# A change to a kernel

A Trainium2 kernel in Tile. Each change is traced through the code before it is run; then its result is given, and at the end why.

## The inputs

From the reference program:

~~~python
D_MODEL = 1024
BATCH = 1
SEQ = 512
DEPTH = 1
MIX_WIDTH = D_MODEL
RET_HEADS = 4
RET_DK = MIX_WIDTH // (2 * RET_HEADS)
RET_DV = MIX_WIDTH // (2 * RET_HEADS)
RET_WIDTH = RET_HEADS * RET_DV
RET_CHUNK = 128
DIFF_HEADS = 4
DIFF_DQK = MIX_WIDTH // (4 * DIFF_HEADS)
DIFF_DV = 2 * DIFF_DQK
DIFF_WIDTH = DIFF_HEADS * DIFF_DV
Q_BLOCK = 128
IN_SPLITS = [RET_HEADS * RET_DK, RET_HEADS * RET_DK, RET_WIDTH, RET_WIDTH,
             DIFF_HEADS * 2 * DIFF_DQK, DIFF_HEADS * 2 * DIFF_DQK, DIFF_WIDTH]
IN_COLS = sum(IN_SPLITS)
IN_OFFSETS = [int(o) for o in np.cumsum(IN_SPLITS)[:-1]]
PEER_HEADS = 8
PEER_TOPK = 16
N_KEYS = 128
N_EXPERTS = N_KEYS * N_KEYS
PEER_DQ = 256
PEER_TOKEN_BLOCK = 128
RMS_EPS = 1e-6
NEG_INF = -1e30
CHUNK = 64
EPS = 1e-6
N_HEADS_A = 8
N_KV_A = 2
HEAD_DIM = 64
ROT_DIM = HEAD_DIM // 4
ROPE_THETA = 500000.0
N_IDX_HEADS = 8
IDX_DIM = 32
IDX_ROT_DIM = IDX_DIM // 4
TOPK_MAX = 256
WIDTH_A = N_HEADS_A * HEAD_DIM
N_POOL_GROUPS = 4
def setup_inputs(seed=0):
    out = dict(first_inputs(seed))
    for name, value in second_inputs(seed + 1).items():
        if name != "x":
            out[name + "_2"] = value
    return out
def setup_inputs(seed=0):
    import zlib
    import numpy as np
    out = dict(_drawn_inputs(seed))
    spreads = {}
    factors = {'diff_lambda': 6.481,
     'diff_subln_g': 3.642,
     'norm_ffn_g': 3.312,
     'norm_g_2': 5.734,
     'merge_bias_2': 8.0,
     'q_norm_g_2': 8.0,
     'k_norm_g_2': 8.0}
    for name, (base, spread) in spreads.items():
        noise = np.random.default_rng([zlib.crc32(name.encode()), seed]).standard_normal(out[name].shape)
        drawn = base * np.exp(spread * noise) if base else spread * noise
        out[name] = __import__('jax').numpy.asarray(drawn.astype(out[name].dtype))
    for name, factor in factors.items():
        out[name] = (out[name] * factor).astype(out[name].dtype)
    return out
~~~

## The kernel

This version passes the check below. Parts that the changes do not touch are left out, as marked.

~~~python
from contextlib import ExitStack
import numpy as np
import concourse.bass as bass
import concourse.tile as tile
from concourse import mybir
F32 = mybir.dt.float32
F32R = mybir.dt.float32r
BF16 = mybir.dt.bfloat16
F16 = mybir.dt.float16
I32 = mybir.dt.int32
U32 = mybir.dt.uint32
AF = mybir.ActivationFunctionType
OP = mybir.AluOpType
AX = mybir.AxisListType
P = 128
D = 1024
T = 512
NT = T // P
EPS = 1e-6
NEG = -1e30
GONE = -3e38
TWO_PI = 2.0 * np.pi
LI = 0.8 - 0.6 * float(np.exp(-0.0))
def shape_constants():
# ... lines 25 to 36 left out
    parts["row"] = np.tile(np.arange(float(P)), (P, 1))
    half = r // 64
    parts["blk"] = np.where(half[None, :] <= half[:, None], 0.0, NEG)
    parts["iota"] = np.tile(np.arange(16.0), (P, 1))
    fa = np.float32(500000.0) ** (-np.arange(8, dtype=np.float32) / np.float32(8))
    fi = np.float32(500000.0) ** (-np.arange(4, dtype=np.float32) / np.float32(4))
    parts["freq"] = np.tile(np.concatenate([fa, fi]).astype(np.float32), (P, 1))
    cnt = np.stack([1.0 / np.minimum(np.arange(16) + 1, w) for w in (2, 4, 8, 16)])
    parts["icnt"] = np.tile(cnt.reshape(1, -1), (P, 1))
    at, out = {}, []
    n = 0
    for k, v in parts.items():
        v = np.asarray(v, np.float32)
        at[k] = (n, v.shape[1])
        n += v.shape[1]
        out.append(v)
    return np.ascontiguousarray(np.concatenate(out, axis=1)), at
def bcast_rows(ap, n):
    return bass.AP(tensor=ap.tensor, offset=ap.offset, ap=[[0, P], [1, n]])
class Net:
    def __init__(self, tc, ctx, a, const_at, dbg=None):
# ... lines 58 to 61 left out
        pool = lambda name, bufs=1, **k: ctx.enter_context(tc.tile_pool(name=name, bufs=bufs, **k))
# ... lines 63 to 66 left out
        self.ident = self.const(self.keep, "ident")
        self.xs, self.ei, self.gw, self.s = {}, {}, {}, {}
        self.xd = [self.dram.tile([P, D], F32, name=f"xd{t}") for t in range(NT)]
        self.xnd = {t: self.dram.tile([P, D], F32, name=f"xnd{t}") for t in GATHER}
        self.half = self.keep.tile([P, 16], F32, name="half")
        nc.gpsimd.memset(self.half, -0.5)
        self.picks, self.act = {}, {}
        self.turn = 0
        self.whole = True
        self.last = None
    def behind(self):
        return self.tc.issue_after(self.last.ins) if self.last else ExitStack()
    def load(self, pool, ts, src):
        for t in ts:
            xt = pool.tile([P, D], F32, name=f"x{t % 3}")
            self.nc.sync.dma_start(xt, src(t))
            self.xs[t] = xt
    def const(self, pool, name, **k):
        o, n = self.const_at[name]
        t = pool.tile([P, n], F32, name="c_" + name, **k)
        self.nc.sync.dma_start(t, self.a["consts"][:, o:o + n])
        return t
    def row(self, pool, ap, n, name, **k):
        t = pool.tile([P, n], F32, name=name, **k)
        self.nc.sync.dma_start(t, bcast_rows(ap, n))
        return t
    def show(self, name, ap, idx=None):
        if name in self.dbg:
            o = self.a["dbg_" + name]
            self.nc.sync.dma_start(o if idx is None else o[idx], ap)
    def acc(self):
        return self.ps.tile([P, 512], F32, name="acc", bufs=4)
    def sc(self):
        return self.ps.tile([P, 512], F32, name="sc", bufs=2)
    def sa(self, i):
        return self.acc() if i % 2 else self.sc()
    def tr(self):
        return self.ps.tile([P, 4, P], F32, name="tr", bufs=2)
    def split(self, hi, lo, src, eng=None):
        self.nc.scalar.activation(hi, src, AF.Copy)
        (eng or self.nc.vector).tensor_tensor(lo, src, hi.bitcast(F32), OP.subtract)
    def rstd(self, ss, n, width):
        nc = self.nc
        ms = self.wk.tile([P, 16], F32, name="ms", bufs=3)
        nc.vector.tensor_scalar(ms[:, :n], ss, 1.0 / width, EPS, op0=OP.mult, op1=OP.add)
        r = self.wk.tile([P, 16], F32, name="rstd", bufs=3)
        self.root = nc.gpsimd.tensor_tensor(r[:, :n], ms[:, :n], self.half[:, :n], OP.pow)
        return r
    def norm(self, out, x, g, scratch=None):
        nc = self.nc
        ss = self.wk.tile([P, 1], F32, name="ss", bufs=3)
        nc.scalar.activation(out if scratch is None else scratch, x, AF.Square, accum_out=ss)
        r = self.rstd(ss, 1, D)
        nc.vector.scalar_tensor_tensor(out, x, r[:, :1], g, op0=OP.mult, op1=OP.mult)
    def tsplit(self, hl, src, k0, i, bank=None, whole=None):
        nc = self.nc
        for j in range(0, src.shape[1] // P, 4):
# ... lines 124 to 127 left out
            if len(hl) == 1:
                nc.scalar.activation(hl[0][at], p, AF.Copy)
            else:
                self.split(hl[0][at], hl[1][at], p)
            if whole is not None:
                nc.scalar.activation(whole[:, j:j + 4, :], p, AF.Copy)
    def pair(self, n):
        if n == 1 and self.whole:
            if self.lone:
                return self.tp.tile([P, 8, P], F32, name="Tone"),
            return self.tp.tile([P, 8, P], F32, name="Thi", padded_shape=[P, 8, self.tpn * P]),
        hi = self.tp.tile([P, 8, n * P], F32R, name="Thi", padded_shape=[P, 8, self.tpn * P])
        lo = self.tp.tile([P, 8, n * P], F32R, name="Tlo", padded_shape=[P, 8, self.tpn * P])
        return hi, lo
    def weights(self, w, c0, n, nk, whole=False):
        nc = self.nc
        v = lambda b: b[:, :2 * n].rearrange("p (a n) -> p a n", a=2)
        for kk in range(0, nk, 2):
            self.turn += 1
            if whole and self.turn % 3:
                raw = v(self.ws.tile([P, D], F32R, name=("whi", "wlo")[self.turn % 3 - 1], bufs=3)).bitcast(F32)
            else:
                raw = v(self.wr.tile([P, D], F32, name="raw", bufs=self.nraw))
            self.loaded = nc.sync.dma_start(raw, w[kk * P:(kk + 2) * P, c0:c0 + n].rearrange("(a p) n -> p a n", p=P))
            parts = [raw]
            if not whole:
                parts = [v(self.ws.tile([P, D], F32R, name=x, bufs=3)) for x in ("whi", "wlo")]
                self.split(*parts, raw, nc.gpsimd if self.turn % self.lo_of[1] < self.lo_of[0] else None)
            for i in range(2):
                yield kk + i, [x[:, i, :] for x in parts]
    @staticmethod
    def passes(x, w):
        if len(x) == 1:
            return [(x[0], w[0])]
        return [(x[0], w[0]), (x[0], w[1]), (x[1], w[0])]
    def proj(self, hl, w, c0, n, nk, ntile, evac, k0=0):
        ps = [self.acc() for _ in range(ntile)]
        for k, parts in self.weights(w, c0, n, nk, len(hl) == 1):
            for i in range(ntile):
                ws = self.passes([x[:, k0 + k, i * P:(i + 1) * P] for x in hl], parts)
                for q, (x, y) in enumerate(ws):
                    self.nc.tensor.matmul(ps[i][:, :n], x, y, start=k == 0 and q == 0,
                                          stop=k == nk - 1 and q == len(ws) - 1)
        for i in range(ntile):
            evac(i, ps[i][:, :n])
    def projT(self, hl, w, c0, ntile, dst, scales, pool):
        nc = self.nc
        ncol = ntile * P
        if ntile == 1 and len(hl) == 2:
            def evac(i, p):
                t = pool.tile([P, 512], F32, name="once", bufs=OB, padded_shape=[P, 640])
                nc.scalar.activation(t, p, AF.Copy)
                q = self.tr()
                for c in range(4):
                    nc.tensor.transpose(q[:, c, :], t[:, c * P:(c + 1) * P], self.ident)
                if len(set(scales)) == 1:
                    nc.scalar.activation(dst, q, AF.Copy, scale=scales[0])
                else:
                    for c in range(4):
                        nc.scalar.activation(dst[:, c, :], q[:, c, :], AF.Copy, scale=scales[c])
            self.proj(hl, w, c0, 512, 8, 1, evac)
            return
        ps = [self.acc() for _ in range(4)]
        for k, parts in self.weights(w, c0, 512, 8, len(hl) == 1):
            for c in range(4):
                ws = self.passes([x[:, c * P:(c + 1) * P] for x in parts], [x[:, k, :] for x in hl])
                for q, (x, y) in enumerate(ws):
                    nc.tensor.matmul(ps[c][:, :ncol], x, y, start=k == 0 and q == 0, stop=k == 7 and q == len(ws) - 1)
        for c in range(4):
            nc.scalar.activation(dst[:, c, :], ps[c][:, :ncol], AF.Copy, scale=scales[c])
    def mixer_setup(self, pool):
        nc, a = self.nc, self.a
        self.b1 = pool
        self.rkT = pool.tile([P, 4, T], F32, name="rkT")
        self.dkT = pool.tile([P, 4, T], F32, name="dkT")
        self.rv = pool.tile([P, NT, 512], F32, name="rv")
        self.dv = pool.tile([P, NT, 512], F32, name="dv")
# ... lines 205 to 207 left out
        lam = pool.tile([P, 4], F32, name="lam")
        with self.tc.tile_pool(name="lp", bufs=1) as lpp:
            lp = self.row(lpp, a["diff_lambda"], 256, "lp")
            scr = lpp.tile([P, 64], F32, name="scr")
# ... lines 212 to 220 left out
    def masks(self):
        self.rmask, self.abias = self.const(self.b1, "ret"), self.const(self.b1, "ali")
    def mixer(self, ts):
# ... lines 224 to 229 left out
        hl = self.pair(n)
# ... lines 231 to 233 left out
        for i, t in enumerate(ts):
            h = self.hn.tile([P, D], F32, name="h")
            self.norm(h, self.xs[t], g)
            self.tsplit(hl, h, 0, i)
        if t0 == 0:
            self.masks()
        with tc.tile_pool(name="mq", bufs=1) as mq, tc.tile_pool(name="mw", bufs=2) as mw:
            dqT = mq.tile([P, 4, n * P], F32, name="dqT")
            mix = mq.tile([P, n, D], F32, name="mixed")
            def put(dst, i0=0, f=AF.Copy):
                return lambda i, p: nc.scalar.activation(dst[:, i0 + i, :], p, f)
            if t0:
                self.lo_of = LO2F
            self.projT(hl, w, 2560, n, self.dkT[:, :, cols], [1.0] * 4, self.hn)
            self.lead = self.loaded
            if t0 and LO2N == 1:
                self.lo_of = LO2
            self.proj(hl, w, 3072, 512, 8, n, put(self.dv, t0))
            if t0 and LO2N == 2:
                self.lo_of = LO2
            self.projT(hl, w, 2048, n, dqT, [64 ** -0.5 / s for s in slopes], mw)
            if MARK == 1: self.last = self.last or self.loaded
            soft, heads = {}, {}
            def front(i, t, h):
                w_ = (t + 1) * P
                pe = []
                sm = mw.tile([P, 2], F32, name="sm", bufs=DEEP + 2)
# ... lines 261 to 265 left out
                r = mw.tile([P, 3], F32, name="rc", bufs=DEEP + 2)
# ... lines 267 to 270 left out
            def back(i, t, h):
                if h == 0:
                    heads[0] = mw.tile([P, 512], F32, name="heads", bufs=1)
                e, r = soft.pop((i, h))
                aT = self.transposed(mw, e, t + 1)
                o = self.tr()[:, 0, :]
                for j in range(t + 1):
                    nc.tensor.matmul(o, aT[:, j, :], self.dv[:, j, h * P:(h + 1) * P], start=j == 0, stop=j == t)
                nc.scalar.activation(heads[0][:, h * P:(h + 1) * P], o, AF.Copy, scale=r)
                if h == 3:
                    self.headnorm(heads[0], lambda h: self.gs, mix[:, i, 512:1024])
# ... lines 282 to 284 left out
            qT = mq.tile([P, 4, n * P], F32, name="rqT")
            sg = mq.tile([P, n, 512], F32, name="sg")
# ... lines 287 to 294 left out
            for i, t in enumerate(ts):
# ... lines 296 to 298 left out
                for h in range(4):
                    s = self.sa(h)
                    for j in range(t + 1):
                        nc.tensor.matmul(s[:, j * P:(j + 1) * P], self.rkT[:, h, j * P:(j + 1) * P], qT[:, h, qs],
                                         start=True, stop=True)
                    pt = mw.tile([P, w_], F32, name="PT", padded_shape=[P, T])
# ... lines 305 to 311 left out
            for c in (0, 512):
                def add(i, p):
                    x = self.xs[ts[i]][:, c:c + 512]
                    nc.vector.tensor_tensor(x, p, x, OP.add)
                self.proj(hl, self.a["w_out"][0], c, 512, 8, n, add)
            for t in ts:
                self.show("x1", self.xs[t], slice(t * P, (t + 1) * P))
    def expo(self, pool, s, bias, n, sm, name, scale=1.0, bufs=2):
        nc = self.nc
        e = pool.tile([P, n], F32, name=name, padded_shape=[P, T], bufs=bufs)
        mx = pool.tile([P, 1], F32, name="mx", bufs=4)
        nc.vector.tensor_tensor_reduce(e, s, bias, -scale, -GONE, OP.add, OP.min, accum_out=mx)
        nc.scalar.activation(e, e, AF.Exp, bias=mx, scale=-1.0, accum_out=sm)
        return e
    def transposed(self, pool, src, n):
        nc = self.nc
        p = self.tr()
        for j in range(n):
            nc.tensor.transpose(p[:, j, :], src[:, j * P:(j + 1) * P], self.ident)
        t = pool.tile([P, n, P], F32, name="aT", padded_shape=[P, 4, P])
        nc.scalar.activation(t, p[:, :n, :], AF.Copy)
        return t
    def headnorm(self, o, scale, dst):
        nc = self.nc
        ss = self.wk.tile([P, 4], F32, name="hss", bufs=3)
        for h in range(4):
            s = slice(h * P, (h + 1) * P)
            nc.scalar.activation(dst[:, s], o[:, s], AF.Square, accum_out=ss[:, h:h + 1])
        r = self.rstd(ss, 4, P)
        for h in range(4):
            s = slice(h * P, (h + 1) * P)
            nc.vector.scalar_tensor_tensor(dst[:, s], o[:, s], r[:, h:h + 1], scale(h), op0=OP.mult, op1=OP.mult)
    def top16(self, lists):
        nc = self.nc
        for r in (slice(0, 8), slice(8, 16)):
            for v, ix, src in lists:
                nc.vector.max(v[:, r], src)
            for v, ix, src in lists:
                nc.vector.max_index(ix[:, r], v[:, r], src)
            if r.start == 0:
                for v, ix, src in lists:
                    nc.vector.match_replace(src, v[:, r], src, GONE)
    def select_setup(self, pool):
        nc = self.nc
        iota = self.const(pool, "iota")
        self.iota = self.keep.tile([P, 16], BF16, name="iotab")
        nc.vector.tensor_copy(self.iota, iota)
        self.skT = pool.tile([P, 16, P], F32, name="skT")
        for j in range(0, 16, 4):
            sk = self.skT[:, j:j + 4, :]
            with self.tc.issue_after(self.lead.ins):
                nc.sync.dma_start(sk, self.a["peer_subkeys"][0, j // 2:j // 2 + 2].rearrange("h p k d -> k (h p) d"))
            p = self.tr()
# ... lines 365 to 367 left out
    def scores(self, ts, sp, sw):
        nc, a, tc = self.nc, self.a, self.tc
        n = len(ts)
        hl = self.pair(n)
        with self.behind():
            g = self.row(sw, a["norm_ffn_g"], D, "grow", bufs=1)
        for i, t in enumerate(ts):
            xn = sw.tile([P, D], F32, name="xnt")
            self.norm(xn, self.xs[t], g)
            o = DENSE.index(t) * P if t in DENSE else None
            self.tsplit(hl, xn, 0, i, whole=None if o is None else self.xw[:, :, o:o + P])
            if t in GATHER:
                nc.sync.dma_start(self.xnd[t], xn)
            nc.sync.dma_start(self.xd[t], self.xs[t])
        self.normed = self.root.ins
        for t in ts:
            st = sp.tile([P, 16, P], F32, name=f"s{t}", bufs=1)
            self.s[t] = st
        for b in range(4):
            qT = sw.tile([P, 4, n * P], F32, name="pqT")
            self.projT(hl, a["peer_wq"][0], b * 512, n, qT, [1.0] * 4, sw)
            for i, t in enumerate(ts):
# ... lines 390 to 393 left out
                nc.scalar.activation(self.s[t][:, 4 * b:4 * b + 4, :].rearrange("p a b -> p (a b)"), p, AF.Copy)
        return hl
    def select(self, t, sw, idx, parts=1):
        nc = self.nc
        n = 8 // parts
        flat = lambda x: x.rearrange("p a b -> p (a b)")
        dense = t not in GATHER
        eng = [nc.gpsimd if t and c in SPOOL else nc.vector for c in "abcdefgh"]
        if not dense:
            ei, gws = self.picks[t]
            self.ei[t], self.gw[t] = ei, flat(gws)
        for part in range(parts):
            h0 = part * n
            full, f3 = [P, n, 16, 16], [P, n, 16]
            v = sw.tile([P, n, 2, 16], F32, name="v")
            ix = sw.tile([P, n, 2, 16], U32, name="ix")
            self.top16([(v[:, h, q, :], ix[:, h, q, :], self.s[t][:, 2 * (h0 + h) + q, :])
                        for h in range(n) for q in range(2)])
            cand = sw.tile([P, n, 136], F32, name="cand", bufs=1)
# ... lines 413 to 417 left out
            cv = sw.tile(f3, F32, name="cv")
            ci = sw.tile(f3, U32, name="ci")
            self.top16([(cv[:, h, :], ci[:, h, :], cand[:, h]) for h in range(n)])
            ixb = sw.tile([P, n, 2, 16], BF16, name="ixb", bufs=1)
            eng[2].tensor_copy(ixb, ix)
            cu = sw.tile([P, 3, n, 16], U32, name="cu", bufs=1)
# ... lines 424 to 426 left out
            cf = sw.tile([P, 3, n, 16], F32, name="cf", bufs=1)
            nc.vector.tensor_copy(cf, cu)
            ab = sw.tile([P, 2, n, 16], BF16, name="ab", bufs=1)
            d = sw.tile(f3, F32, name="d", bufs=1)
# ... lines 431 to 434 left out
            fnd = sw.tile([P, 3, n, 16], F32, name="fnd", bufs=2)
            for q in range(2):
                oh = sw.tile(full, BF16, name="oh", bufs=1)
# ... lines 438 to 442 left out
                nc.vector.tensor_tensor(fnd[:, q], oh[:, :, :, 0], oh[:, :, :, 1], OP.add)
            gw = fnd[:, 2] if dense else gws[:, h0:h0 + n]
            sm = sw.tile([P, n], F32, name="gsm")
            eng[7].tensor_tensor(gw, cv, cv[:, :, 0:1].to_broadcast(f3), OP.subtract)
# ... lines 447 to 450 left out
            if not dense:
                nc.vector.scalar_tensor_tensor(ei[:, h0 * 16:(h0 + n) * 16], flat(fnd[:, 0]), 128.0, flat(fnd[:, 1]),
                                               op0=OP.mult, op1=OP.add)
        if dense:
            self.show("gw", flat(gw), slice(t * P, (t + 1) * P))
            p = self.wide()
            for j in range(3):
                self.picked = nc.tensor.transpose(p[:, j, :], flat(fnd[:, j]), self.ident).ins
            o = DENSE.index(t) * P
            nc.scalar.activation(idx[:, 0:2, o:o + P], p[:, 0:2, :], AF.Copy)
            nc.scalar.activation(self.gk[:, o:o + P], p[:, 2, :], AF.Copy)
    def room(self, t, pool):
        self.picks[t] = pool.tile([P, P], I32, name=f"ei{t}"), pool.tile([P, 8, 16], F32, name=f"gw{t}")
        self.act[t] = pool.tile([P, P], F32, name=f"act{t}")
    def gather(self, t, hold):
        nc, a = self.nc, self.a
        ei, gw = self.ei[t], self.gw[t]
        act = self.act[t]
        pause = self.normed if t == 0 else None
        xn = self.ga.tile([P, D], F32, name="gx", bufs=1)
        nc.sync.dma_start(xn, self.xnd[t])
        for k in range(P):
            r = self.fetch(a["peer_u"][0], ei, k, self.mark if k >= hold else pause if k >= PAUSE else None)
            nc.vector.scalar_tensor_tensor(r, r, 1.0, xn, op0=OP.mult, op1=OP.mult, accum_out=act[:, k:k + 1])
        nc.scalar.activation(act, act, AF.Gelu)
        nc.vector.tensor_tensor(act, act, gw, OP.mult)
        x = self.ga.tile([P, D], F32, name="gx", bufs=1)
        nc.sync.dma_start(x, self.xd[t])
        for k in range(P):
            r = self.fetch(a["peer_v"][0], ei, k, self.mark if P + k >= hold else pause)
            nc.vector.scalar_tensor_tensor(x, r, act[:, k:k + 1], x, op0=OP.mult, op1=OP.add)
        if t == GATHER[-1]:
            self.xs = {t: x}
        else:
            nc.sync.dma_start(self.xd[t], x)
    def fetch(self, src, ei, k, hold):
        r = self.ga.tile([P, D], F32, name="rows", bufs=ROWS)
        with self.tc.issue_after(hold) if hold else ExitStack():
            self.nc.gpsimd.indirect_dma_start(out=r, out_offset=None, in_=src,
                                              in_offset=bass.IndirectOffsetOnAxis(ap=ei[:, k:k + 1], axis=0))
        return r
    def spread(self, idx, sa, sb, gb):
        nc = self.nc
        full = [P, P, 4]
        cr = gb.tile([P, 4, P], F32, name="A", bufs=AB)[:, 0, :]
        o, _ = self.const_at["row"]
        nc.sync.dma_start(cr, self.a["consts"][:, o:o + P])
        row4 = gb.tile(full, F16, name="row4", bufs=1)
        nc.scalar.activation(row4, cr[:, :, None].to_broadcast(full), AF.Copy)
        for t in range(0, sa.shape[2], 4):
            p = self.acc()
            E1 = gb.tile(full, F16, name="E1", bufs=AB)
            E2 = gb.tile([P, 4, P], F32, name="E2", bufs=AB)
            A = gb.tile([P, 4, P], F32, name="A", bufs=AB)
            nc.vector.tensor_tensor(E1, row4, idx[:, 0, None, t:t + 4].to_broadcast(full), OP.is_equal)
            nc.vector.tensor_tensor(E2, row4.rearrange("p a t -> p t a"),
                                    idx[:, 1, t:t + 4, None].to_broadcast(E2.shape), OP.is_equal)
            for i in range(4):
                nc.scalar.activation(A[:, i, :], E1[:, :, i], AF.Copy, scale=self.gk[:, t + i:t + i + 1])
            for i in range(4):
                nc.tensor.matmul(p[:, i * P:(i + 1) * P], E2[:, i, :], A[:, i, :], start=True, stop=True)
            g = p.rearrange("p (t a) -> p a t", t=4)
            d = sa[:, 0:EARLY, t:t + 4]
            nc.vector.tensor_tensor(d, g[:, 0:EARLY, :], d, OP.mult)
            nc.vector.tensor_copy(sa[:, EARLY:, t:t + 4], g[:, EARLY:SA, :])
            if t % 8:
                nc.vector.tensor_copy(sb[:, :, t:t + 4], g[:, SA:, :])
            else:
                nc.scalar.activation(sb[:, :, t:t + 4], g[:, SA:, :], AF.Copy)
            if t == HOLD:
                self.sb_last = sb[:, 0, t:t + 1]
                self.hold(gb)
    def wide(self):
        return self.ps.tile([P, 4, P], F32, name="acc", bufs=4)
    def up(self, e, hl, nt, dst, pool, half, bank=None):
        nc = self.nc
        u = self.st.tile([P, D], F32, name="raw", bufs=RAW)
        self.lastu = nc.sync.dma_start(u, self.a["peer_u"][0, e * P:(e + 1) * P, :])
        h = self.sc()
        for f in range(2):
            uT = [pool.tile([P, 4, P], x.dtype, name="uT", bufs=half) for x in hl]
            self.tsplit(uT, u[:, f * 512:(f + 1) * 512], 0, 0, bank)
            for k in range(4):
                ps = self.passes([x[:, k, :] for x in uT], [x[:, 4 * f + k, 0:nt] for x in hl])
                for q, (x, y) in enumerate(ps):
                    nc.tensor.matmul(h[:, :nt], x, y, start=f == k == q == 0, stop=f == 1 and k == 3 and q == len(ps) - 1)
        nc.scalar.activation(dst, h[:, :nt], AF.Gelu)
    def hold(self, gb):
        t = gb.tile([P, 1], F32, name="held")
        self.mark = self.nc.gpsimd.tensor_copy(t, self.sb_last).ins
    def early(self, e, hl, nt, wp, bufs, pool, half):
        w = wp.tile([P, nt], F32, name="w", bufs=bufs)
        self.up(e, hl, nt, w, pool, half)
        return w
    def dense(self, ts, hl, sa, sb, dn, ue):
        nc, a = self.nc, self.a
        n = len(ts)
        nt = n * P
        mm = nc.tensor.matmul
        slot = lambda e: sa[:, e, :] if e < SA else sb[:, e - SA, :]
        V = {}
        def vp(e):
            V[e] = dn.tile([P, D], F32, name="v", bufs=VB)
            nc.sync.dma_start(V[e], a["peer_v"][0, e * P:(e + 1) * P, :])
        def op(e):
            v, w = [V.pop(e)], [slot(e)]
            if e % MIX[1] < MIX[0]:
                for x in (v, w):
                    hl_ = [dn.tile(list(x[0].shape), F32R, name=f"h{x[0].shape[1]}", bufs=1),
                           dn.tile(list(x[0].shape), F32R, name=f"l{x[0].shape[1]}", bufs=1)]
                    self.split(*hl_, x[0])
                    x[:] = hl_
            for i in range(n):
                for c in range(2):
                    ps = self.passes([x[:, i * P:(i + 1) * P] for x in w], [x[:, c * 512:(c + 1) * 512] for x in v])
                    for q, (x, y) in enumerate(ps):
                        mm(o[i][c], x, y, start=e == q == 0, stop=e == P - 1 and q == len(ps) - 1)
        o = [[self.acc() for _ in range(2)] for _ in range(n)]
        for e in range(VB - 1):
            vp(e)
        done = first = EARLY + WX
        for e in range(P):
            if e + VB - 1 < P:
                vp(e + VB - 1)
            op(e)
            while done < P and done - first < (e + 1) * (P - first) / LASTUP:
                nc.vector.tensor_tensor(slot(done), slot(done), self.early(done, hl, nt, dn, 1, ue, HALFE), OP.mult)
                done += 1
        self.sums = dict(zip(ts, o))
    def after(self, t):
        nc = self.nc
        if t in self.xs:
            x = self.xs[t]
        else:
            x = self.hn.tile([P, D], F32, name="x2")
            nc.sync.dma_start(x, self.xd[t])
        for c, o in enumerate(self.sums.pop(t, ())):
            h = x[:, c * 512:(c + 1) * 512]
            nc.vector.tensor_tensor(h, o, h, OP.add)
        self.show("x2", x, slice(t * P, (t + 1) * P))
        return x
    def rope_tables(self, pool, keep):
        nc, a = self.nc, self.a
        pi = pool.tile([P, NT], I32, name="pi")
        nc.sync.dma_start(pi, a["positions_2"][0].rearrange("(n p) -> p n", p=P))
        freq = self.const(pool, "freq")
        pf = pool.tile([P, NT], F32, name="pf")
        nc.vector.tensor_copy(pf, pi)
        full = [P, NT, 12]
        ang = pool.tile(full, F32, name="ang")
        nc.vector.tensor_tensor(ang, pf[:, :, None].to_broadcast(full), freq[:, None, :].to_broadcast(full), OP.mult)
        k = pool.tile(full, F32, name="kk")
# ... lines 603 to 611 left out
        sin = keep.tile(full, F32, name="sin")
        cos = keep.tile(full, F32, name="cos")
# ... lines 614 to 621 left out
    def rope(self, pool, x, n, half, cos, sin):
        nc = self.nc
        f = [P, n, half]
        t1, t2 = x[:, :, 0:half], x[:, :, half:2 * half]
        c, s = cos[:, None, :].to_broadcast(f), sin[:, None, :].to_broadcast(f)
        w = pool.tile([P, 4, n, half], F32, name=f"rope{half}", bufs=1)
        nc.vector.tensor_tensor(w[:, 0], t1, c, OP.mult)
        nc.vector.tensor_tensor(w[:, 1], t2, s, OP.mult)
        nc.vector.tensor_tensor(w[:, 2], t1, s, OP.mult)
        nc.vector.tensor_tensor(w[:, 3], t2, c, OP.mult)
        nc.vector.tensor_tensor(t1, w[:, 0], w[:, 1], OP.subtract)
        nc.vector.tensor_tensor(t2, w[:, 2], w[:, 3], OP.add)
    def second_setup(self, pool):
        nc, a = self.nc, self.a
        self.gains = [self.row(self.hn, a[x], D, x, bufs=1) for x in ("final_norm_g", "norm_g_2")]
        self.psc = self.row(pool, a["pool_scale_2"], 512, "psc")
        gqk = pool.tile([P, 2, 64], F32, name="gqk")
        nc.sync.dma_start(gqk[:, 0], bcast_rows(a["q_norm_g_2"], 64))
        nc.sync.dma_start(gqk[:, 1], bcast_rows(a["k_norm_g_2"], 64))
        nc.vector.tensor_scalar(gqk[:, 0], gqk[:, 0], 64 ** -0.5, None, op0=OP.mult)
        self.gqk = gqk
        self.blk = self.const(pool, "blk")
        self.icnt = self.const(pool, "icnt")
        self.pw = pool.tile([P, 4, P], F32, name="pw")
        nc.sync.dma_start(self.pw, a["pool_w_2"][0].rearrange("g c d -> c g d"))
        self.kT = pool.tile([P, T], F32, name="kT2")
        self.kiT = pool.tile([P, T], F32, name="kiT")
        self.vn = pool.tile([P, NT, P], F32, name="vn")
        self.tail = pool.tile([P, 4, 16], F32, name="tail")
        nc.gpsimd.memset(self.tail, 0.0)
    def second(self, ts, bp, bw):
        nc, a = self.nc, self.a
# ... lines 654 to 657 left out
        hl = self.pair(n)
        g_fin, g_2 = self.gains
        G = bp.tile([P, n, 2 * D], F32, name="G", padded_shape=[P, GN, 2 * D])
        for i, t in enumerate(ts):
            x = self.after(t)
            h = G[:, i, 0:D] if i else self.hn.tile([P, D], F32, name="h2", bufs=1)
# ... lines 664 to 669 left out
        qk = bp.tile([P, n, 640], F32, name="qk", padded_shape=[P, GN, 640])
        qi = bp.tile([P, n, 296], F32, name="qi", padded_shape=[P, GN, 296])
        za = bp.tile([P, n, 512], F32, name="za", padded_shape=[P, GN, 512])
        zb = bp.tile([P, n, 512], F32, name="zb", padded_shape=[P, GN, 512])
        uT = bp.tile([P, 4, wide], F32, name="uT", padded_shape=[P, 4, 16 + GN * P])
        def put_q(i, p):
            nc.scalar.activation(qk[:, i, 0:512], p, AF.Copy)
        def put_kv(i, p):
            nc.scalar.activation(qk[:, i, 512:640], p[:, 0:128], AF.Copy)
            nc.vector.tensor_copy(self.vn[:, ts[i], :], p[:, 128:256])
            nc.vector.tensor_copy(qi[:, i, 0:20], p[:, 256:276])
        def put_qi(i, p):
            nc.scalar.activation(qi[:, i, 20:296], p, AF.Copy)
        self.proj(hl, w, 788, 276, 8, n, put_qi)
        self.proj(hl, w, 512, 276, 8, n, put_kv)
        qT = bp.tile([P, 4, ncol], F32, name="qT2", padded_shape=[P, 4, GN * P])
        qiT = bp.tile([P, 2, ncol], F32, name="qiT", padded_shape=[P, 2, GN * P])
        for i, t in enumerate(ts):
# ... lines 688 to 690 left out
            kr = bw.tile([P, 4, 32], F32, name="kr", bufs=1)
            nc.gpsimd.tensor_copy(kr, y[:, 8:9, :].to_broadcast([P, 4, 32]))
            p = self.tr()
            for c in range(2):
                nc.tensor.transpose(p[:, c, :], qi[:, i, c * P:(c + 1) * P], self.ident)
            nc.tensor.transpose(p[:, 2, :], kr.rearrange("p a d -> p (a d)"), self.ident)
            nc.scalar.activation(qiT[:, :, i * P:(i + 1) * P], p[:, 0:2, :], AF.Copy)
            nc.scalar.activation(self.kiT[:, t * P:(t + 1) * P], p[:, 2, :], AF.Copy)
        bm = self.index(ts, qiT, qi, bw)
        self.proj(hl, w, 0, 512, 8, n, put_q)
        for i, t in enumerate(ts):
            x = qk[:, i, :].rearrange("p (h d) -> p h d", d=64)
            sq = bw.tile([P, 10, 64], F32, name="once", bufs=OB)
            nc.vector.tensor_tensor(sq, x, x, OP.mult)
            ss = bw.tile([P, 10], F32, name="qss")
            nc.vector.tensor_reduce(ss, sq, AX.X, OP.add)
            r = self.rstd(ss, 10, 64)
            nc.vector.tensor_tensor(x, x, r[:, :10, None].to_broadcast([P, 10, 64]), OP.mult)
            nc.vector.tensor_tensor(x[:, 0:8], x[:, 0:8], self.gqk[:, 0, None, :].to_broadcast([P, 8, 64]), OP.mult)
            nc.vector.tensor_tensor(x[:, 8:10], x[:, 8:10], self.gqk[:, 1, None, :].to_broadcast([P, 2, 64]), OP.mult)
            self.rope(bw, x, 10, 8, self.cos[:, t, 0:8], self.sin[:, t, 0:8])
            xr = bw.tile([P, 4, 2, 64], F32, name="once", bufs=OB, padded_shape=[P, 5, 2, 64])
            nc.gpsimd.tensor_copy(xr, x[:, 0:8].rearrange("p (g c) d -> p c g d", g=2))
            p = self.tr()
            for c in range(4):
                nc.tensor.transpose(p[:, c, :], xr[:, c].rearrange("p g d -> p (g d)"), self.ident)
            nc.scalar.activation(qT[:, :, i * P:(i + 1) * P], p, AF.Copy)
            p = self.tr()
            nc.tensor.transpose(p[:, 0, :], qk[:, i, 512:640], self.ident)
            nc.scalar.activation(self.kT[:, t * P:(t + 1) * P], p[:, 0, :], AF.Copy)
        def put_za(i, p):
            nc.scalar.activation(za[:, i, :], p, AF.Silu)
        def put_zb(i, p):
            nc.scalar.activation(zb[:, i, :], p, AF.Silu)
            nc.gpsimd.tensor_tensor(zb[:, i, :], zb[:, i, :], self.psc, OP.mult)
        self.proj(hl, w, 1064, 512, 8, n, put_za)
        nc.vector.tensor_copy(uT[:, :, 0:16], self.tail)
        self.projT(hl, w, 1576, n, uT[:, :, 16:], [1.0] * 4, bw)
        nc.vector.tensor_copy(self.tail, uT[:, :, ncol:])
        self.proj(hl, w, 2088, 512, 8, n, put_zb)
        av = qk[:, :, 0:512]
        self.attend(ts, qT, bm, av, bw)
        for b in range(4):
            mb = self.row(bw, a["merge_bias_2"][0, b // 2, (b % 2) * 512:], 512, "once", bufs=OB, padded_shape=[P, 640])
            def put_g(i, p):
                d = G[:, i, b * 512:(b + 1) * 512]
                nc.vector.tensor_tensor(d, p, mb, OP.add)
                nc.scalar.activation(d, d, AF.Sigmoid)
            self.proj(hl, w, 2600 + b * 512, 512, 8, n, put_g)
        hl = self.pair(n)
        pl = self.pooled(uT, t0, ncol, bw)
        for i, t in enumerate(ts):
            p = self.acc()
            for c in range(4):
                nc.tensor.matmul(p[:, c * P:(c + 1) * P], pl[:, c, i * P:(i + 1) * P], self.pw[:, c, :], start=True, stop=True)
            bv = bw.tile([P, 512], F32, name="once", bufs=OB, padded_shape=[P, 640])
            nc.vector.tensor_tensor(bv, p, zb[:, i, :], OP.mult)
            self.show("b2", bv, slice(t * P, (t + 1) * P))
            self.tsplit(hl, bv, 4, i, self.wide)
        for c in (0, 512):
            def put_b(i, p):
                d = G[:, i, D + c:D + c + 512]
                nc.vector.tensor_tensor(d, p, d, OP.mult)
            self.proj(hl, a["w_branch_b_2"][0], c, 512, 4, n, put_b, k0=4)
        for i, t in enumerate(ts):
            nc.vector.tensor_tensor(av[:, i, :], av[:, i, :], za[:, i, :], OP.mult)
            self.show("a2", av[:, i, :], slice(t * P, (t + 1) * P))
            self.tsplit(hl, av[:, i, :], 0, i)
        for c in (0, 512):
            def put_a(i, p):
                d, o = G[:, i, c:c + 512], G[:, i, D + c:D + c + 512]
                nc.vector.tensor_tensor(d, p, d, OP.mult)
                nc.vector.tensor_tensor(d, o, d, OP.add)
            self.proj(hl, a["w_branch_a_2"][0], c, 512, 4, n, put_a)
        hl = self.pair(n)
        for i in range(n):
            self.tsplit(hl, G[:, i, 0:D], 0, i)
        for c in (0, 512):
            def put_o(i, p):
                o = bw.tile([P, 512], F32, name="once", bufs=OB, padded_shape=[P, 640])
                nc.sync.dma_start(o, self.xd[ts[i]][:, c:c + 512])
                nc.vector.tensor_tensor(o, p, o, OP.add)
                nc.sync.dma_start(a["out"][0, ts[i] * P:(ts[i] + 1) * P, c:c + 512], o)
            self.proj(hl, a["w_out_2"][0], c, 512, 8, n, put_o)
    @staticmethod
    def staged(steps, front, back):
        for k in range(len(steps) + DEEP):
            if k < len(steps):
                front(*steps[k])
            if k >= DEEP:
                back(*steps[k - DEEP])
    def index(self, ts, qiT, qi, pool):
        nc = self.nc
        sel = {}
        for i, t in enumerate(ts):
# ... lines 786 to 789 left out
            isc = pool.tile([P, n], F32, name="isc", padded_shape=[P, T])
            for h in range(8):
# ... lines 792 to 794 left out
                rl = pool.tile([P, n], F32, name="rl", padded_shape=[P, T])
                nc.scalar.activation(rl, s[:, :n], AF.Relu)
                if h == 0:
                    nc.vector.tensor_scalar(isc, rl, wi[:, 0:1], None, op0=OP.mult)
                else:
                    nc.vector.scalar_tensor_tensor(isc, rl, wi[:, h:h + 1], isc, op0=OP.mult, op1=OP.add)
            nc.vector.tensor_tensor(isc[:, n - P:n], isc[:, n - P:n], self.blk, OP.add)
            sel[t] = isc
        for _ in range(16):
            for isc in sel.values():
                m8 = pool.tile([P, 8], F32, name="m8", bufs=4)
                nc.vector.max(m8, isc)
                nc.vector.match_replace(isc, m8, isc, GONE)
        for isc in sel.values():
            nc.vector.tensor_scalar(isc, isc, GONE / 2, NEG, op0=OP.is_gt, op1=OP.mult)
        return {**sel, 0: self.blk}
    def attend(self, ts, qT, bm, av, pool):
        nc = self.nc
        sums, soft = {}, {}
        def front(i, t, h):
            n = (t + 1) * P
            if h == 0:
                sums[i] = pool.tile([P, 8], F32, name="asm")
            r = slice(64 * (h // 4), 64 * (h // 4) + 64)
            s = self.sc()
            nc.tensor.matmul(s[:, :n], qT[r, h % 4, i * P:(i + 1) * P], self.kT[r, :n], start=True, stop=True)
            sm = sums[i][:, h:h + 1]
            soft[i, h] = self.expo(pool, s[:, :n], bm[t][:, :n], n, sm, "pe", bufs=PEB)
            nc.vector.reciprocal(sm, sm)
        def back(i, t, h):
            eT = self.transposed(pool, soft.pop((i, h)), t + 1)
            o = self.tr()[:, 0, 0:64]
            for j in range(t + 1):
                nc.tensor.matmul(o, eT[:, j, :], self.vn[:, j, 64 * (h // 4):64 * (h // 4) + 64],
                                 start=j == 0, stop=j == t)
            nc.scalar.activation(av[:, i, h * 64:(h + 1) * 64], o, AF.Copy, scale=sums[i][:, h:h + 1])
        self.staged([(i, t, h) for i, t in enumerate(ts) for h in range(8)], front, back)
    def pooled(self, uT, t0, ncol, pool):
        nc = self.nc
        wide = 16 + ncol
        for c in range(4):
            u = uT[:, c, :]
            w = 2 << c
            cur, lead = u, 0
            for step in range(c + 1):
                sh = 1 << step
                nx = pool.tile([P, wide], F32, name="psum_", padded_shape=[P, 16 + GN * P])
                lead += sh
                nc.vector.tensor_tensor(nx[:, lead:], cur[:, lead:], cur[:, lead - sh:wide - sh], OP.add)
                cur = nx
            if t0 == 0:
                f = pool.tile([P, 16], F32, name="pfirst")
                nc.vector.tensor_tensor(f, cur[:, 16:32], self.icnt[:, c * 16:(c + 1) * 16], OP.mult)
                nc.vector.tensor_tensor(f, f, u[:, 16:32], OP.subtract)
            nc.vector.scalar_tensor_tensor(u[:, 16:], cur[:, 16:], 1.0 / w, u[:, 16:], op0=OP.mult, op1=OP.subtract)
            if t0 == 0:
                nc.vector.tensor_copy(u[:, 16:32], f)
        return uT[:, :, 16:]
ROWS = 4
RAW = 3
HALFE = 4
WX = 9
DEEP = 1
PEB = 2
P0B = 2
VB = 2
EARLY = 37
SA = 72
MIX = (1, 2)
LASTUP = 124
LO1 = (0, 1)
LO2 = (0, 1)
LO2F = (1, 2)
LO2N = 3
LO3 = (1, 1)
HOLD = 252
HOLDS = [168, 0]
AB = 3
DENSE = [1, 2]
GATHER = [0, 3]
WHOLE = True
OB = 2
SPOOL = "d"
WHOLE0 = True
PAUSE = 128
SP0 = 2
SP3 = 1
MARK = 4
GROUPS = [[0, 1, 2], [3]]
GN = max(len(g) for g in GROUPS)
def build(tc, a, const_at, dbg=None):
    with ExitStack() as ctx:
        n = Net(tc, ctx, a, const_at, dbg)
        pool = lambda name, bufs=1, **k: tc.tile_pool(name=name, bufs=bufs, **k)
        n.ga = ctx.enter_context(pool("ga", 2, side="right"))
        n.room(0, ctx.enter_context(pool("g0", side="right")))
        first(n, pool, ctx)
        n.wr = n.st
        n.tpn, n.nraw, n.whole, n.lone, n.lo_of = GN, RAW, WHOLE, False, LO3
        with pool("tp2") as n.tp, pool("hn2", 2) as n.hn, pool("ws2") as n.ws, pool("b2") as b2, \
                pool("bp") as bp, pool("bw", 2) as bw:
            for t, hold in zip(GATHER, HOLDS):
                n.gather(t, hold)
            with n.tc.issue_after(n.lastu.ins):
                n.second_setup(b2)
            for ts in GROUPS:
                n.second(ts, bp, bw)
def first(n, pool, ctx):
    n.tpn, n.nraw = 3, 4
    n.whole, n.lone = WHOLE0, True
    nd = len(DENSE) * P
    with ExitStack() as right:
        with pool("xe") as n.xe, pool("tp1") as n.tp, pool("ws1") as n.ws, pool("sk") as sk:
            n.wr = n.ws
            with pool("b1") as b1, pool("hn") as n.hn:
                n.mixer_setup(b1)
                n.lo_of = LO1
                n.mixer([0])
                n.select_setup(sk)
                with pool("sp") as sp, pool("se", 2) as se:
                    with pool("sw", 2) as sw:
                        n.scores([0], sp, sw)
                    n.select(0, se, None, SP0)
                n.lo_of = LO2
                n.mixer([1, 2, 3])
            g3 = ctx.enter_context(pool("g3", side="right"))
            n.room(3, g3)
            n.st = ctx.enter_context(pool("st", side="right"))
            picks = right.enter_context(ExitStack())
            ix = picks.enter_context(pool("idx", side="right"))
            idx = ix.tile([P, 2, nd], F16, name="idx")
            n.gk = ix.tile([P, nd], F32, name="gk")
            n.xw = ix.tile([P, 8, nd], F32, name="xw")
            keys = ExitStack()
            late = keys.enter_context(pool("late", side="right"))
            se = keys.enter_context(pool("se", side="right"))
            with pool("sw", 2) as sw:
                n.scores([1, 2, 3], late, sw)
            with pool("rt") as rt:
                n.rope_tables(rt, g3)
        with pool("ue") as ue, pool("sa") as sap:
            sa = sap.tile([P, SA, nd], F32, name="sa")
            for e in range(EARLY):
                n.up(e, [n.xw], nd, sa[:, e, :], ue, HALFE, n.wide if e % 2 else None)
            for t in DENSE + [3]:
                n.select(t, se, idx, SP3 if t == 3 else 1)
            keys.close()
            with pool("sb") as sbp:
                sb = sbp.tile([P, P - SA, nd], F32, name="sb")
                with pool("gb", 2) as gb:
                    with n.tc.issue_after(n.picked):
                        ahead = [n.early(EARLY + i, [n.xw], nd, gb, WX, ue, HALFE) for i in range(WX)]
                    n.spread(idx, sa, sb, gb)
                    for i, w in enumerate(ahead):
                        n.nc.vector.tensor_tensor(sa[:, EARLY + i, :], sa[:, EARLY + i, :], w, OP.mult)
                with pool("dx") as dx:
                    dh = [dx.tile([P, 8, nd], F32R, name=f"dh{i}") for i in range(2)]
                    n.split(*dh, n.xw)
                    picks.close()
                    with pool("dn", 2) as dn:
                        n.dense(DENSE, dh, sa, sb, dn, ue)
_INS = ["x", "norm_mix_g", "w_in", "diff_lambda", "diff_subln_g", "w_out", "norm_ffn_g", "peer_wq", "peer_subkeys",
        "peer_u", "peer_v", "final_norm_g", "positions_2", "norm_g_2", "w_in_2", "merge_bias_2", "q_norm_g_2",
        "k_norm_g_2", "pool_w_2", "pool_scale_2", "w_branch_a_2", "w_branch_b_2", "w_out_2"]
def kernel(**inputs):
    import concourse.bacc as _bacc
    from concourse.bass_utils import run_bass_kernel_spmd as _run
    nc = _bacc.Bacc("TRN2", target_bir_lowering=False, num_devices=1)
    consts, const_at = shape_constants()
    arrays, a = {}, {}
    for name in _INS:
        v = np.ascontiguousarray(inputs[name])
        arrays["in_" + name] = v
        a[name] = nc.dram_tensor("in_" + name, v.shape, mybir.dt.from_np(v.dtype), kind="ExternalInput").ap()
    arrays["consts"] = consts
    a["consts"] = nc.dram_tensor("consts", consts.shape, F32, kind="ExternalInput").ap()
    a["out"] = nc.dram_tensor("out", (1, T, D), F32, kind="ExternalOutput").ap()
    with tile.TileContext(nc, schedule_with_timeline_sim=True) as tc:
        build(tc, a, const_at)
    r = _run(nc, [arrays], core_ids=[0])
    return r.results[0]["out"]
~~~

## The check

Each version is built for the chip and then run in the instruction-level simulator with its race detector on. The run must end, and the outputs must be finite and agree with the reference within bounds. A version can fail by a data race, a semaphore race, a deadlock, NaN or inf, wrong values, a read of memory that it has not written, or a refusal by the build. The simulator fills memory that was never written with NaN and refuses most reads of bytes that still belong to an earlier tile. Tile gives a tile its slot at its first write; tiles of one tag take their slots in the order in which the code first writes them, while other ready work may be reordered; a deadlock over slots is found when the kernel is built.

## Change 1, to the kernel above

~~~diff
--- before.py
+++ after.py
@@ -477,6 +477,9 @@
         x = self.ga.tile([P, D], F32, name="gx", bufs=1)
         nc.sync.dma_start(x, self.xd[t])
         for k in range(P):
+            if t == GATHER[-1] and k == REST:
+                yield
+                hold, self.mark = 0, self.scaled
             r = self.fetch(a["peer_v"][0], ei, k, self.mark if P + k >= hold else pause)
             nc.vector.scalar_tensor_tensor(x, r, act[:, k:k + 1], x, op0=OP.mult, op1=OP.add)
         if t == GATHER[-1]:
@@ -534,10 +537,15 @@
                 ps = self.passes([x[:, k, :] for x in uT], [x[:, 4 * f + k, 0:nt] for x in hl])
                 for q, (x, y) in enumerate(ps):
                     nc.tensor.matmul(h[:, :nt], x, y, start=f == k == q == 0, stop=f == 1 and k == 3 and q == len(ps) - 1)
-        nc.scalar.activation(dst, h[:, :nt], AF.Gelu)
+        h = h[:, :nt]
+        nc.scalar.activation(h if dst is None else dst, h, AF.Gelu)
+        return h
     def hold(self, gb):
         t = gb.tile([P, 1], F32, name="held")
         self.mark = self.nc.gpsimd.tensor_copy(t, self.sb_last).ins
+    def link(self, e, hl, nt, dst, pool, half):
+        h = self.up(e, hl, nt, None, pool, half)
+        self.nc.vector.tensor_tensor(dst, dst, h, OP.mult)
     def early(self, e, hl, nt, wp, bufs, pool, half):
         w = wp.tile([P, nt], F32, name="w", bufs=bufs)
         self.up(e, hl, nt, w, pool, half)
@@ -568,7 +576,7 @@
         o = [[self.acc() for _ in range(2)] for _ in range(n)]
         for e in range(VB - 1):
             vp(e)
-        done = first = EARLY + WX
+        done = first = EARLY + WX + LINK
         for e in range(P):
             if e + VB - 1 < P:
                 vp(e + VB - 1)
@@ -722,7 +730,7 @@
             nc.scalar.activation(za[:, i, :], p, AF.Silu)
         def put_zb(i, p):
             nc.scalar.activation(zb[:, i, :], p, AF.Silu)
-            nc.gpsimd.tensor_tensor(zb[:, i, :], zb[:, i, :], self.psc, OP.mult)
+            self.scaled = nc.gpsimd.tensor_tensor(zb[:, i, :], zb[:, i, :], self.psc, OP.mult).ins
         self.proj(hl, w, 1064, 512, 8, n, put_za)
         nc.vector.tensor_copy(uT[:, :, 0:16], self.tail)
         self.projT(hl, w, 1576, n, uT[:, :, 16:], [1.0] * 4, bw)
@@ -730,6 +738,7 @@
         self.proj(hl, w, 2088, 512, 8, n, put_zb)
         av = qk[:, :, 0:512]
         self.attend(ts, qT, bm, av, bw)
+        next(self.rest, None)
         for b in range(4):
             mb = self.row(bw, a["merge_bias_2"][0, b // 2, (b % 2) * 512:], 512, "once", bufs=OB, padded_shape=[P, 640])
             def put_g(i, p):
@@ -854,6 +863,8 @@
 RAW = 3
 HALFE = 4
 WX = 9
+LINK = 2
+REST = 56
 DEEP = 1
 PEB = 2
 P0B = 2
@@ -894,7 +905,8 @@
         with pool("tp2") as n.tp, pool("hn2", 2) as n.hn, pool("ws2") as n.ws, pool("b2") as b2, \
                 pool("bp") as bp, pool("bw", 2) as bw:
             for t, hold in zip(GATHER, HOLDS):
-                n.gather(t, hold)
+                n.rest = n.gather(t, hold)
+                next(n.rest, None)
             with n.tc.issue_after(n.lastu.ins):
                 n.second_setup(b2)
             for ts in GROUPS:
@@ -947,6 +959,8 @@
                     n.spread(idx, sa, sb, gb)
                     for i, w in enumerate(ahead):
                         n.nc.vector.tensor_tensor(sa[:, EARLY + i, :], sa[:, EARLY + i, :], w, OP.mult)
+                for e in range(EARLY + WX, EARLY + WX + LINK):
+                    n.link(e, [n.xw], nd, sa[:, e, :] if e < SA else sb[:, e - SA, :], ue, HALFE)
                 with pool("dx") as dx:
                     dh = [dx.tile([P, 8, nd], F32R, name=f"dh{i}") for i in range(2)]
                     n.split(*dh, n.xw)
~~~

### Trace

1. The diff in order.
 - `gather`: becomes a generator. For `t == GATHER[-1]` (3), at `k == REST`, it yields, then sets `hold` to 0 and `self.mark` to `self.scaled`. Tags `rows` and `gx`.
 - `up`: `dst` may be None, in which case Gelu is written back to its PSUM tile, tag `sc`. It returns that tile.
 - `link`: new; multiplies `dst` by the PSUM result.
 - `dense`: the first late expert moves from 46 to 48.
 - `put_zb`: keeps the Pool instruction in `self.scaled`.
 - `second`: `next(self.rest, None)` after `attend`.
 - Constants: `LINK = 2`, `REST = 56`.
 - `build`: gathers are made and advanced once.
 - `first`: links experts 46 and 47 after `spread`, before `dx`.

2. Does the generator run every gather row? `GATHER = [0, 3]`. For t = 0 no `yield` is reached, so the first `next` runs all 128 u rows and 128 v rows, and the default None absorbs the end. For t = 3 the first `next` emits 128 u rows and v rows 0 to 55, and stops at k = 56. `second([0,1,2])` resumes it after `attend`, emitting rows 56 to 127. In group `[3]`, `next` on the finished generator returns None. All rows are emitted once.

3. Is `self.scaled` set by the time of the resume? `self.proj(hl, w, 2088, 512, 8, n, put_zb)` stands before `attend`, and `put_zb` ran for i = 0, 1, 2, so `scaled` is the third Pool multiply. With `hold = 0`, `P + k >= hold` holds and `fetch` issues behind it. Both are Pool instructions, the multiply is traced earlier, and nothing before it needs the later rows. No cycle arises there.

4. Do the operands of `link` hold? For e = 46 and 47, `e < SA` (72), so `dst` is `sa[:, e, :]`, shape [128, 256]. `spread` wrote it: `nc.vector.tensor_copy(sa[:, EARLY:, t:t + 4], g[:, EARLY:SA, :])` covers 37 to 71 for every t from 0 to 252. `h[:, :nt]` is 256 fp32 columns, 1 KiB of one bank, written by matmuls first. The Gelu reads and writes PSUM in fp32 on ScalarE, and VectorE then takes one PSUM input and one SBUF input; the Trainium skill's PSUM page allows at most one PSUM tensor input to VectorE. `n.xw` is alive, because `picks.close()` comes later. `ue` is open, and `u` comes from `st`.

5. Is every expert multiplied once? 0 to 36 in `spread`, 37 to 45 by `ahead`, 46 and 47 by `link`, 48 to 127 in `dense`. At e = 0 the loop runs while `done - 48 < 80/124`, which handles 48 only; that is ahead of `op(1)`. By e = 123 the bound is 80, so `done` reaches 128. `op(46)` and `op(47)` read bytes already multiplied. This closes.

6. What else did the end of `gather` do? It holds `if t == GATHER[-1]: self.xs = {t: x}`. Formerly that ran before any `second`. It now runs only on the resume, inside `second([0,1,2])` after `attend`. But `second` starts with `x = self.after(t)`, and `after` decides by `if t in self.xs: x = self.xs[t]`. What does `self.xs` hold at that point?

7. The printed assignments are `self.xs, ... = {}` in `__init__`, `self.xs[t] = xt` in `load`, and the replacement in `gather`. `mixer` and `scores` read `self.xs[t]` for t = 0 and for 1, 2, 3, so the map has keys 0 to 3 after `first`. The t = 0 gather takes the `else` branch, writing `self.xd[0]` and leaving the map alone. Parts of `mixer`, `select` and `second` are left out, among them the `load` call, which must be in `mixer`. A clearing ahead of `after` inside `second` would also drop {3: x}, which the passing version needs for group `[3]`.

8. So for t = 0, 1, 2 `after` no longer takes the branch `nc.sync.dma_start(x, self.xd[t])`; it picks the old tiles named `x0`, `x1`, `x2`. Their pool is evidently `n.xe` (the pool name is otherwise unused in the printed lines), opened with one buffer. `x{t % 3}` gives t = 0 and t = 3 the same tag `x0`. `xe` closes before `with pool("ue") as ue, pool("sa") as sap`, so those pools reuse its bytes.

9. What do accesses this late do to the slots? A release depends on all accessors of its tile. For t = 1, `after` runs `nc.vector.tensor_tensor(h, o, h, OP.add)` on the old `x1`, with `o` from `self.sums`, which `dense` produces. Hence the release of `x1` waits for `dense`. `dense` needs `sa` and the `ue` tiles, whose space follows the freed `xe`, so they wait for that release. The cycle is: `sa`/`ue` space, release of `x1`, add in `after(1)`, `dense`, `sa`.

10. A second one: the t = 3 tile of tag `x0` needs the single slot of the t = 0 tile, whose release now waits for its read in `after(0)`. An output of that read lives in `hn2`, opened after `first` has ended, on space freed by stages that need the t = 3 row. Even without a stall, row block 0 would come without the PEER sum that `gather(0)` put in `xd[0]`.

11. Weighing: `link`, the row order and the hold close. The moved assignment of `self.xs` is certain on every schedule, since the order of tracing fixes it. The slot cycle comes first, when the build schedules; a refused read of reused bytes is next if releases are cut off at pool close, and wrong values for block 0 come last. The forecast is a deadlock over slots.

Verdict before the run: it deadlocks (chance of passing: 5 in 100).

### Result

The version deadlocked.

~~~text
DeadlockException: Deadlock detected!
Tile x0_1111 (needed by I-1112, InstDMACopy from kernel.py::82) is waiting for a slot of tag 'x0' (without tag= or offset=, a tile's tag is its name) of pool 'xe' (bufs=1); all of that tag's slots are held by x0_125.
Tile whi_1285 (needed by I-1287, InstActivation from kernel.py::106) is waiting for a slot of tag 'whi' (without tag= or offset=, a tile's tag is its name) of pool 'ws1' (bufs=3); all of that tag's slots are held by whi_1195, whi_1225, whi_1255.
Tile raw_1392 (needed by I-1393, InstDMACopy from kernel.py::151) is waiting for a slot of tag 'raw' (without tag= or offset=, a tile's tag is its name) of pool 'ws1' (bufs=4); all of that tag's slots are held by raw_1283, raw_1320, raw_1344, raw_1368.
If the tiles on a line above must be live at the same time, raise bufs= for their tag or give some of them another tag.
  line 986, in kernel: with tile.TileContext(nc, schedule_with_timeline_sim=True) as tc:
~~~

## Trying a fix

Steps 6 and 10 found it: `x0_1111`, written by the copy I-1112, waits for the one `xe` slot of `x0_125`, which `after(0)` still reads through the stale `self.xs`. The `whi` and `raw` waits are likely downstream. The map must be replaced before the yield.

~~~diff
--- before.py
+++ after.py
@@ -479,4 +479,5 @@
         for k in range(P):
             if t == GATHER[-1] and k == REST:
+                self.xs = {t: x}
                 yield
                 hold, self.mark = 0, self.scaled
~~~

At the yield `x` is the live `gx` tile, so `after` finds only key 3 and reloads blocks 0, 1 and 2 from `xd`. Block 3 is read in the second group, after rows 56 to 127 are traced. No tile or byte is added over the version before change 1. Remaining risk: an order or semaphore fault in `link` or in fetches behind `self.scaled`, hidden until now. Both check out in the printed lines, so a pass is likely. Chance of passing: 86 in 100.

The patched version passed the check.

The pass confirms that a map replaced before the `yield` cures the fault; the patched version was not run on a chip. No order is added and nothing of the change is given up: `link`, the split at `REST` and the later hold stay. The assignment at the end of `gather` now only repeats the new one, so moving it ahead of the loop would also do. That the `whi` and `raw` waits follow from the first remains likely, not shown by itself. One wording above needs mending: `after(0)` reads nothing itself, since `self.sums` has no key 0 and no debug output is on. It returns the old tile, and the reads of it stand in the left-out lines of `second` that follow.

## Why change 1 failed

The deciding rule is Tile's: a tile's slot is released only after all accessors of the tile, wherever the code traces them. A stale entry in `self.xs` that `second` then uses therefore adds a reader to an old tile and keeps its slot taken.

Before the change, both gathers ran to their end ahead of the first `second`, so the map held only the t = 3 row, and `after` loaded the other blocks from `self.xd`.

On a chip. The build stops while the instructions are being ordered, so no program exists and nothing reaches a chip.

The trace in hindsight. The verdict was right. Steps 6 and 10 decided it: the late assignment, and the shared tag with its single slot.

Step 9 led with the release of `x1` waiting for `dense`. That cycle may exist as well, but the message names no `x1` tile; the wait it reports is the one that step 10 called "A second one". Both would follow from one cause. Step 10 misplaced the late read: `after(0)` finds no sums to add and only hands the tile back, so its readers are in left-out lines of `second`. Rows 0 to 55 and 56 to 127, and experts 46 and 47, recount correctly.

Step 7 guessed where the left-out `load` call stands, and steps 8 to 10 guessed which space is reused. The missing gather sum for block 0, in step 10, follows from the code and was not seen in a run. The patched version removes it with the same line, and its pass bears out what the trace found sound in `link`, the row order and the hold.

To carry over. When a function becomes a generator, list the object state assigned after the `yield` and check every reader that is now traced before it. A stale entry in a tile map also holds that tile's slot until its late reader.
